# A change to a kernel

A Trainium2 kernel in raw Bass. Each change is traced through the code before it is run; then its result is given, and at the end why.

## The inputs

From the reference program:

~~~python
D_MODEL = 1024
BATCH = 1
SEQ = 256
DEPTH = 1
GRID_W = 64
CTX_LEN = 256
M_HEADS = 8
M_QK_DIM = 64
M_V_DIM = 128
M_QK = M_HEADS * M_QK_DIM
M_V = M_HEADS * M_V_DIM
M_CHUNK = 64
H_HEADS = 8
H_K_DIM = 128
H_V_DIM = 128
H_K = H_HEADS * H_K_DIM
H_V = H_HEADS * H_V_DIM
H_CHUNK = 16
FFN_HIDDEN = 2816
N_MOD = 9
EPS = 1e-6
PROJ_SIZES = (M_QK, M_QK, M_V, M_V, 2 * M_HEADS, 2 * M_HEADS,
              H_K, 2 * H_K, H_V, H_V, D_MODEL, D_MODEL)
DEPTH_2 = 2
D_FF = 2816
NSA_HEADS = 8
NSA_GROUPS = 2
NSA_HPG = NSA_HEADS // NSA_GROUPS
NSA_DH = 64
CMP_BLOCK = 32
CMP_STRIDE = 16
CMP_HIDDEN = 256
SEL_BLOCK = 64
SEL_TOPN = 16
WINDOW = 512
Q_BLOCK = 64
GLA_HEADS = 4
GLA_DK = 128
GLA_DV = 256
GLA_RANK = 16
GLA_TAU = 16.0
GLA_CHUNK = 64
REL_BUCKETS = 32
REL_MAX_DIST = 1024
NEG = -1e30
D_IN = sum(W_IN_SPLITS)
_drawn_inputs = setup_inputs
def setup_inputs(seed=0):
    out = dict(first_inputs(seed))
    for name, value in second_inputs(seed + 1).items():
        if name != "x":
            out[name + "_2"] = value
    return out
def setup_inputs(seed=0):
    import zlib
    import numpy as np
    out = dict(_drawn_inputs(seed))
    spreads = {}
    factors = {'mlstm_norm': 4.247,
     'hgrn_lb_logits': 5.844,
     'hgrn_norm': 2.743,
     'cmp_pos_k_2': 4.309,
     'gla_a_b_2': 2.905,
     'ffn2_norm': 3.015}
    for name, (base, spread) in spreads.items():
        noise = np.random.default_rng([zlib.crc32(name.encode()), seed]).standard_normal(out[name].shape)
        drawn = base * np.exp(spread * noise) if base else spread * noise
        out[name] = jnp.asarray(drawn.astype(out[name].dtype))
    for name, factor in factors.items():
        out[name] = (out[name] * factor).astype(out[name].dtype)
    return out
~~~

## The kernel

This version passes the check below. Parts that the changes do not touch are left out, as marked.

~~~python
import math
import numpy as np
import concourse.bass as bass
from concourse import mybir
from contextlib import ExitStack
F32 = mybir.dt.float32
F32R = mybir.dt.float32r
I32 = mybir.dt.int32
ALU = mybir.AluOpType
ACT = mybir.ActivationFunctionType
AX = mybir.AxisListType
P = 128
D = 1024
KD = D // P
S = 256
ST = S // P
F = 2816
FT = F // P
N = 512
CW = 4
FIRST = 16512
SLOTS = 4
# ... lines 23 to 28 left out
def build(nc, t, out):
    ctx = ExitStack()
    with ctx:
# ... lines 32 to 39 left out
        AT_XT = FIRST + 4 * SLOTS * CW * N
        AT_ARENA = AT_XT + 4 * KD * 2 * S
        def parts(name, at, *shape):
            return nc.alloc_sbuf_tensor_at(name, [P, *shape], F32R, offset=at)
# ... lines 44 to 70 left out
        gT = room(0, FT, 2 * S)
# ... lines 72 to 76 left out
        sum_c = [room(FT * 2 * S, 2, N), room(25600, 2, N)]
        xTl = room(13312, KD, 2 * S)
        xTl_r = parts("xT_low_parts", AT_ARENA + 4 * 13312, KD, 2 * S)
        high = parts("ring_high", AT_ARENA + 4 * 17408, SLOTS, CW * N)
# ... lines 81 to 86 stand in the diff
        cross = room(3072, 2, 2, S)
        both = room(4096, 2, 2, S)
# ... lines 89 to 99 left out
        Hm = room(10240, ST, D)
# ... lines 101 to 106 left out
        hTm_high, hTm_low = (parts(name, AT_ARENA + 4 * at, KD, S) for name, at in (("hTm_high", 17408), ("hTm_low", 19456)))
        hTx_high, hTx_low = (parts(name, AT_ARENA + 4 * at, KD, S) for name, at in (("hTx_high", 10240), ("hTx_low", 13312)))
        yTm_high, yTm_low = (parts(name, AT_ARENA + 4 * at, KD, S) for name, at in (("yTm_high", 6144), ("yTm_low", 8192)))
        part = room(4096, 4, N)
# ... lines 111 to 117 left out
        qh = room(12288, 4, S)
        QP = [room(10240 + 1024 * d, 4, S) for d in range(2)]
        KX = [room(13312 + 2048 * d, 2, 4, S) for d in range(2)]
# ... lines 121 to 130 left out
        rows = xn[:, :, :].rearrange("p a b -> p (a b)")
# ... lines 132 to 201 left out
        r2 = room(7168, ST, D)
        hT_high, hT_low = (parts(name, AT_ARENA + 4 * at, KD, S) for name, at in (("hT_high", 20080), ("hT_low", 22128)))
# ... lines 204 to 222 left out
        pair = [ctx.enter_context(nc.psum_tensor(f"pair{i}", [P, 2, N], F32)) for i in range(4)]
        bank = [pair[i // 2][:, i % 2, :] for i in range(8)]
        acc, trb, misc = bank[0:4], bank[4:6], bank[6:8]
        side = bank[2:4]
# ... lines 227 to 232 left out
        read = [sem(f"chunk_read{i}") for i in range(SLOTS)]
# ... lines 234 to 244 left out
        prod4_done = sem("wide_hidden")
        gh4_done = sem("wide_hidden_high")
# ... lines 247 to 253 left out
        evac = [sem(f"evacuated{i}") for i in range(4)]
        tr_full = sem("transposed")
        tr_out = sem("transposed_out")
# ... lines 257 to 289 left out
        hm_half = sem("matrix_memory_normed")
# ... lines 291 to 319 left out
        side_out = [sem(f"side_products_out{i}") for i in range(2)]
# ... lines 321 to 330 left out
        gm1_sig = sem("second_merge_gate_sigmoid")
# ... lines 332 to 354 left out
        dg_full = sem("diagonal_products")
        kx_done = sem("recurrence_keys")
# ... lines 357 to 366 left out
        class Count:
            def __init__(self):
                self.block = 0
                self.f = self.fstep = self.dn = self.full = self.turn = 0
                self.chunk = self.acc = self.tr = self.bc = self.resid = self.squares = self.sd = self.rstd = self.turned = self.split = self.seq = 0
                self.hn = self.y = self.d = self.e = self.g = self.a = self.p = 0
                self.raw = self.scaled = 0
# ... lines 374 to 380 stand in the diff
                return m
            return FIRST_MIX + layer * (MIX - len(PLAIN)) + sum(i not in PLAIN for i in range(m))
# ... lines 383 to 438 left out
        def _(pe):
            c = Count()
            owed = []
            def mm(o, l, r, start, stop, inc=None):
                m = pe.matmul(o, l, r, start=start, stop=stop)
                if inc is not None:
                    m.then_inc(inc, 1)
                elif owed:
                    m.then_inc(owed.pop(), 1)
            def chunk_wait(n, i=None, per=0):
                pe.wait_ge(loaded[n % SLOTS], up(16 * (n // SLOTS + 1), i, 16 * per))
# ... lines 450 to 554 left out
            def ffn(nt, raw=None, raw_next=False, double=False, bias=False):
# ... lines 556 to 598 left out
                def up_steps(j, f, steps):
                    for half, ks in steps:
                        if f == 0 and half == 0 and raw is None:
                            pe.wait_ge(x_split, c.split - (KD - max(ks.stop, 2) if nt == 4 else 2 - ks.start // 2))
                        o = pair[f % 2][:, half, :]
                        for k in ks:
                            wl, wh = weights(j, 2 * k + half, P)
                            last = half == 1 and k == KD - 1
# ... lines 607 to 618 left out
                def down_tile(j, i):
# ... lines 620 to 626 left out
                    pe.wait_ge(gl4_done if nt == 4 else g_done, c.f + fs[last_chunk] + 1)
# ... lines 628 to 634 stand in the diff
                            pe.wait_ge(prod4_done, c.f + FT)
                        wl, wh = weights(j, 2 * (f % 2) + n, N)
# ... lines 637 to 661 left out
            def down(nt, kt, src):
                for n in range(2):
                    for k in range(kt):
                        q = n * kt + k
                        ch = c.chunk + q // CW
                        if q % CW == 0:
                            chunk_wait(ch)
# ... lines 669 to 712 left out
            def flips(src, u, ready=None, value=None):
                if ready is not None:
                    pe.wait_ge(ready, value)
                for t_ in range(2):
                    if c.tr >= 4:
                        pe.wait_ge(tr_out, c.tr - 3)
                    for j in range(4):
                        m = pe.transpose(turn[c.tr % 4][:, j * P:(j + 1) * P],
                                         src[:, t_, (4 * u + j) * P:(4 * u + j + 1) * P], ident[:, :])
                    m.then_inc(tr_full, 1)
                    c.tr += 1
            def mlstm():
# ... lines 725 to 756 left out
                def values(h):
                    if h >= 1:
                        pe.wait_ge(h_done, h)
                    for d in range(2):
                        pe.wait_ge(pm_done, 2 * h + d + 1)
                        for tt in range(2):
                            keys = [n for n in range(4) if n >= 2 or (n <= tt if d == 0 else n >= tt)]
                            for n in keys:
                                m = pe.matmul(misc[d][:, tt * 129:(tt + 1) * 129],
# ... lines 766 to 788 stand in the diff
                    for i in range(4):
                        g, t_ = divmod(i, 2)
                        n, ts_ = c.acc + i, slice(t_ * P, (t_ + 1) * P)
                        if (part_, i) in between:
                            between[part_, i]()
                        if part_ == 0:
                            bank_wait(n)
                        if i == 0:
                            pe.wait_ge(tr_out, turned - 2 + 2 * part_)
                        for k in range(CW):
                            wl, wh = mix_weights(CW * (2 * part_ + g) + k, slice(0, N), t_ == 0)
                            k_, last = CW * part_ + k, part_ == 1 and k == CW - 1
                            whole = src[0][part_] if type(src[0]) is list else src[0]
                            mm3(acc[n % 4], whole[:, k_, ts_], src[1][:, k_, ts_], wl, wh, k_ == 0, last,
                                acc_full if last else None)
                        if t_:
                            owed.append(read[(c.chunk + 2 * part_ + g) % SLOTS])
                        if raw_next and part_ and i:
                            turn_raw("quad", i - 1, c.acc)
                c.acc += 4
                c.chunk += 4
                c.mix += 4
# ... lines 811 to 840 left out
            def level(hg, l, d):
# ... lines 842 to 845 left out
                if B < 64:
                    if 7 * hg + l:
                        pe.wait_ge(lv_p[d], 7 * hg + l)
                    for i in range(8):
                        st, hh = divmod(i, 4)
                        for half in range(2):
                            ks = slice(st * P + 64 * half, st * P + 64 * half + 64)
                            mm(b[64 * half:64 * half + 64, 64 * i:64 * i + 64], K[:, hh, ks], Q[:, hh, ks],
                               True, True, lv_a[d] if i == 7 and half else None)
                elif B == 64:
                    if hg:
                        pe.wait_ge(half_out, hg)
                    for i in range(8):
                        st, hh = divmod(i, 4)
# ... lines 860 to 862 left out
                else:
                    pe.wait_ge(lv_p[d], 7 * hg + 6)
                    for hh in range(4):
# ... lines 866 to 881 stand in the diff
                    pe.wait_ge(lv_g[d], 9 * hg + 9)
                for hh in range(4):
                    bank_wait(c.acc)
                    for st in range(2):
                        for d in range(2):
                            m = pe.matmul(acc[c.acc % 4][:, st * S:(st + 1) * S],
                                          KX[d][:, 1, hh, st * P:(st + 1) * P], QP[d][:, hh, :],
                                          start=d == 0, stop=d == 1)
                    m.then_inc(acc_full, 1)
# ... lines 891 to 903 stand in the diff
                            mm(acc[c.acc % 4][:, hh * P:(hh + 1) * P], src, vi[:, n, hh * P:(hh + 1) * P],
                               n == 0, n == 3, acc_full if n == 3 and hh == 3 else None)
                    c.acc += 1
            def hgrn():
                pe.wait_ge(permuted, 1)
                def beside(hg, l):
# ... lines 910 to 939 left out
            def bias_toeplitz():
                pe.wait_ge(bias_dma, 32)
                pe.matmul(bank[7][0:H, 0:RW], table, onehot, start=True, stop=True).then_inc(bias_rows, 1)
            def side_wait():
# ... lines 944 to 951 stand in the diff
                return ring_r[:, slot].rearrange("p a b -> p (a b)")[:, at], mix_high(len(mix_chunk) - 2, m)[:, at]
            def group_done():
                owed.append(read[(c.chunk + 1) % SLOTS])
                c.chunk += 2
                c.mix += 2
            def pre_bank():
                if c.pre >= 8:
                    pe.wait_ge(pre_out[c.pre % 8], c.pre // 8)
                c.pre += 1
                return bank[pre_of(c.pre - 1)]
            def pre_settled(banks):
                for n in range(c.pre - 8, c.pre):
# ... lines 964 to 970 stand in the diff
                for part in range(2):
                    if turned is not None:
# ... lines 973 to 979 stand in the diff
                               pre_full if k == KD - 1 else None)
                        if first and part == 0 and b is fs[0][0]:
                            first()
                    for b, ts_ in ts:
                        for k in range(CW * part, CW * part + CW):
                            wl, wh = mix_weights(k, slice(0, width), True)
                            mm3(b[:, 0:width], whole[:, k, ts_], rest[:, k, ts_], wl, wh, k == 0, k == KD - 1,
                                pre_full if k == KD - 1 else None)
                    if part == 0:
                        owed.append(read[c.chunk % SLOTS])
# ... lines 990 to 1001 stand in the diff
                        ts_ = slice(t_ * P, (t_ + 1) * P)
                        for k in range(CW * part, CW * part + CW):
                            wl, wh = mix_weights(k, slice(0, N), n == 0)
                            inc = None
                            if k == KD - 1:
                                inc = side_full
                            elif last and n and k == CW - 1:
                                inc = read[c.chunk % SLOTS]
                            mm3(b, src[0][:, k, ts_], src[1][:, k, ts_], wl, wh, k == 0, k == KD - 1, inc)
# ... lines 1011 to 1028 stand in the diff
                for ht in range(2):
# ... lines 1030 to 1110 left out
                def values(j):
                    if c.ns + j:
                        pe.wait_ge(ns_h, c.ns + j)
                    pe.wait_ge(ns_pa, 2 * (c.ns + j) + 2)
                    pe.wait_ge(ns_pb, 2 * (c.ns + j) + 2)
                    b = out_bank
                    for kind in range(2):
                        for g, f in enumerate(halves):
                            pe.matmul(b[f, 0:S], vsw[:, 0, kind * P + 64 * g:kind * P + 64 * g + 64],
                                      PT[:, g, kind * 384:kind * 384 + S], start=kind == 0, stop=False)
                    for g, f in enumerate(halves):
                        pe.matmul(b[f, 0:S], vcmp[:, g, :], PT[0:15, g, 768:1024], start=False, stop=False)
                    for kind in range(2):
                        for g, f in enumerate(halves):
                            m = pe.matmul(b[f, P:S], vsw[:, 1, kind * P + 64 * g:kind * P + 64 * g + 64],
                                          PT[:, g, kind * 384 + S:kind * 384 + 384], start=False, stop=kind == 1)
                    m.then_inc(ns_o, 1)
# ... lines 1128 to 1150 left out
            def layer():
                ffn(2, raw=("down", c.resid - 4), raw_next=True, double=not c.layer)
                mix_chunk.append(c.chunk)
                c.mix = 0
                c.split += 4
                c.layer += 1
# ... lines 1157 to 1169 stand in the diff
                pre_group((0,), (0, 1), 16, 280, 280)
                m = c.pre - 3
# ... lines 1172 to 1179 left out
                for n in range(4):
# ... lines 1181 to 1186 left out
                    for k in range(CW):
                        wl, wh = mix_weights(CW * g + k, slice(0, N), t_ == 0)
                        mm3(b, oaT_high[:, k, ts_], oaT_low(k)[:, ts_], wl, wh, k == 0, k == CW - 1,
                            side_full if k == CW - 1 else None)
                    c.side += 1
                    if t_:
                        owed.append(read[(c.chunk + g) % SLOTS])
                c.chunk += 2
                c.mix += 2
                pe.wait_ge(tr_out, c.tr)
                side_pair((hT_high, hT_low))
                c.y += 4
                side_pair((hT_high, hT_low), between=lambda: flips(y2, 0, y_done, c.y - 2))
                def sums_settled():
                    for n in (c.side - 2, c.side - 1):
                        pe.wait_ge(side_out[n % 2], n // 2 + 1)
                assert c.acc % 4 == 0
# ... lines 1204 to 1217 left out
        def _(act):
# ... lines 1219 to 1337 left out
            def split(b, j):
                ch = block_chunk[b] + j
                act.wait_ge(loaded[ch % SLOTS], 16 * (ch // SLOTS + 1))
                act.activation(high[:, ch % SLOTS, :],
                               ring[:, ch % SLOTS].rearrange("p a b -> p (a b)"), ACT.Copy).then_inc(high_ready, 1)
            def mix_split(l, m):
                ch = mix_chunk[l + 1] + m
                act.wait_ge(loaded[ch % SLOTS], 16 * (ch // SLOTS + 1))
                if l < 0 and m >= 3:
                    if m in (24, 25):
                        act.wait_ge(permuted, 1)
                    before = mix_chunk[0] + (m - 3 if m < 24 else 19 if m < 26 else m - 2 if m < 46 else max(43, m - 4))
                    act.wait_ge(read[before % SLOTS], before // SLOTS + 1)
                for half in (slice(0, 2 * N), slice(2 * N, 4 * N)):
                    act.activation(mix_high(l, m)[:, half], ring[:, ch % SLOTS].rearrange("p a b -> p (a b)")[:, half],
                                   ACT.Copy).then_inc(mix_high_ready, 1)
            def flips_high(dst, u, grid=False):
                for t_ in range(2):
                    act.wait_ge(tr_full, c.tr + 1)
                    o, src = turned_pair(dst, u, t_, turn[c.tr % 4], grid)
                    act.activation(o, src, ACT.Copy).then_inc(tr_high, 1)
                    c.tr += 1
            def ffn(nt, then_ffn=False, then_mix=None, raw=False, double=False):
                def root_take():
                    c.raw += 1
                    act.wait_ge(root_full, c.raw)
# ... lines 1364 to 1372 stand in the diff
                        act.wait_ge(prod4_done, f - 1)
                    act.activation(sil4[:, f % 2, :], pair[f % 2][:, 0, :], ACT.Silu).then_inc(sil4_done, 1)
                def cross_copy(f):
# ... lines 1376 to 1378 left out
                    act.activation(cross[:, f % 2, :, :], pair[f % 2][:, :, S:2 * S], ACT.Copy).then_inc(cross_done, 1)
                def gate(f):
# ... lines 1381 to 1387 left out
                    act.activation(sil2[:, f % 2, :], both[:, f % 2, 0, :], ACT.Silu).then_inc(sil_done, 1)
# ... lines 1389 to 1431 left out
            def mlstm():
# ... lines 1433 to 1475 left out
                def sides(last):
                    for n in (last - 1, last):
                        act.wait_ge(side_out[n % 2], n // 2 + 1)
                for s in range(H):
# ... lines 1480 to 1486 left out
                    if s == 5:
# ... lines 1488 to 1497 stand in the diff
                act.activation(ssq[:, :], ssq[:, :], ACT.Sqrt).then_inc(hn_sd, 1)
                mix_split(-1, 21)
                flips_high(hTm_high, 0)
                act.activation(grid_low[:, :, S:2 * S], xTl_r[:, :, S:2 * S], ACT.Copy).then_inc(ctx_kept, 1)
# ... lines 1502 to 1653 left out
            def attention():
# ... lines 1655 to 1661 left out
                def turned(j, g):
# ... lines 1663 to 1666 left out
                    act.activation(PT[0:15, g, 768:896], head_banks[g][0][0:15, 384:N], ACT.Copy).then_inc(ns_pa, 1)
                def output(j):
                    act.wait_ge(ns_o, c.ns + j + 1)
                    act.activation(oaT_high[:, j, :], out_bank[:, 0:S], ACT.Copy).then_inc(oa_high, 1)
# ... lines 1671 to 1683 left out
                def values(n):
                    g, t_ = divmod(n, 2)
                    side_take((vb[:, t_, g * N:(g + 1) * N], lambda b: b[:, :], ACT.Identity, rstd[:, t_:t_ + 1]))
                def sigmoid_rest(v, done):
                    for n in (c.side - 2, c.side - 1):
                        act.wait_ge(side_out[n % 2], n // 2 + 1)
# ... lines 1690 to 1698 left out
                def merge_gate_(n, dst, done):
                    g, t_ = divmod(n, 2)
                    side_take((dst[:, t_, g * N:(g + 1) * N], lambda b: b[:, :], ACT.Exp, minus_root[:, t_:t_ + 1]))
                    if n == 3:
                        sigmoid_rest(dst, done)
                def beside(s):
                    l = c.layer - 1
                    if s == 6:
                        act.wait_ge(rb_done, c.layer)
                    for i in range(2):
                        n = 2 * (s % 2) + i
                        if s != 6:
                            mix_split(l, 16 + 2 * s + i)
                        if s < 2:
                            values(n)
                        elif s < 4:
                            gate(n)
                        elif s < 6:
                            merge_gate_(n, y2, gm_sig)
                        else:
                            merge_gate_(n, r2, gm1_sig)
                        if s == 6:
                            mix_split(l, 16 + 2 * s + i)
                    if s == 1:
                        log_decays()
                    elif s == 4:
                        decays()
                    if s in (6, 7):
                        c.side += 2 if s == 6 else 1
# ... lines 1728 to 1736 left out
            def layer(l):
# ... lines 1738 to 1745 left out
                act.dma_start(gainC, t["ggain"][l:l + 1].to_broadcast([P, D])).then_inc(layer_in, 16)
# ... lines 1747 to 1762 stand in the diff
                for t_ in range(2):
# ... lines 1764 to 1767 left out
                act.activation(spare[:, :], ident[:, 0:1], ACT.Copy).then_inc(ga_exp, 1)
# ... lines 1769 to 1822 left out
        def _(dve):
# ... lines 1824 to 2000 left out
            def mix_low(l, m, halves=(0, 1)):
                slot = (mix_chunk[l + 1] + m) % SLOTS
                for n in halves:
                    half = slice(2 * n * N, 2 * (n + 1) * N)
                    dve.wait_ge(mix_high_ready, 2 * split_before(l, m) + n + 1)
                    w = ring[:, slot].rearrange("p a b -> p (a b)")[:, half]
                    dve.tensor_tensor(out=ring_r[:, slot].rearrange("p a b -> p (a b)")[:, half], in0=w,
                                      in1=mix_high(l, m)[:, half], op=ALU.subtract).then_inc(mix_low_ready, 1)
            def flips_low(high_, low_, u, grid=False):
                for t_ in range(2):
# ... lines 2011 to 2014 left out
                    dve.tensor_tensor(out=o, in0=src, in1=h, op=ALU.subtract).then_inc(tr_out, 1)
                    c.tr += 1
            def ffn(nt, update, then_ffn=False, then_mix=None, raw=False, double=False, bias=False, double_next=False):
# ... lines 2018 to 2028 left out
                def product_wide(f):
                    dve.wait_ge(sil4_done, f + 1)
                    dve.tensor_tensor(out=gT[:, f, :], in0=sil4[:, f % 2, :], in1=pair[f % 2][:, 1, :],
# ... lines 2032 to 2038 stand in the diff
                    dve.tensor_tensor(out=both[:, f % 2, :, :], in0=pair[f % 2][:, :, 0:S], in1=cross[:, f % 2, :, :],
# ... lines 2040 to 2278 left out
            def hgrn():
# ... lines 2280 to 2342 left out
                for hg in range(2):
# ... lines 2344 to 2350 left out
                    for d in range(2):
                        mix_low(-1, 28 + 8 * hg + 2 * d)
                        for j in range(4):
                            h = 4 * hg + j
# ... lines 2355 to 2361 stand in the diff
                        step(ins)
                        dve.tensor_tensor(out=QP[d], in0=qh, in1=FX[d][:, 0], op=ALU.mult).then_inc(lv_g[d], 1)
# ... lines 2364 to 2370 left out
                    for l in range(LEVELS):
                        for d in range(2):
                            update(hg, l, d)
                            if l < 6:
# ... lines 2375 to 2381 stand in the diff
                            mix_low(-1, LOWS[hg][l])
# ... lines 2383 to 2396 left out
                for tt in range(2):
                    b = acc[c.acc % 4]
                    ins = normed(1, tt, lambda hh, cols: b[:, hh * P:(hh + 1) * P])
                    ins.then_inc(evac[c.acc % 4], 1)
                    dve.wait_ge(evac[c.acc % 4], c.acc // 4 + 1)
                    c.acc += 1
                dve.memset(spare[:, :], 0.0).then_inc(hx_half, 1)
            def merge_second():
# ... lines 2405 to 2409 left out
                for g in range(2):
                    for t_ in range(2):
# ... lines 2412 to 2416 left out
                        dve.wait_ge(evac[n % 4], n // 4 + 1)
# ... lines 2418 to 2453 left out
            def compress_part(x):
                pre_give(lambda b: dve.tensor_copy(cmp_part[:, x, :], b[:, 0:S]))
# ... lines 2456 to 2459 left out
            def attention(l):
                def maxima(j, g):
                    h = PAIRS * g + j
                    if g == 0:
                        dve.wait_ge(ns_s, c.ns + j + 1)
                    if c.ns + j:
                        dve.wait_ge(ns_t, 2 * (c.ns + j - 1) + g + 1)
                    L = Lb[:, g, :]
                    for i, (lo, hi) in enumerate(SEGMENTS):
                        tt = i % 2
                        if i < 4:
                            src = head_banks[g][i // 2][:, (P if tt else 0):(P + S if tt else P)]
                            b = TB[:, h, 0 if tt else P:S]
                        else:
                            src = head_banks[g][0][:, 384 + 16 * tt:384 + 16 * tt + hi - lo]
                            b = TB[:, h, (31 if tt else 159):S:16]
                        ins = dve.tensor_tensor_reduce(L[:, lo:hi], src, b, 1.0, MASK_FLOOR, ALU.add, ALU.max,
                                                       mx[:, g, i:i + 1])
                    step(ins)
                    dve.tensor_scalar(mx[:, g, :], mx[:, g, :], -1.0, None, ALU.mult).then_inc(ns_m, 1)
# ... lines 2480 to 2525 left out
                def collect_far():
# ... lines 2527 to 2536 left out
                    dve.wait_ge(side_out[c.side % 2], c.side // 2)
# ... lines 2538 to 2571 left out
                def output_low(j):
                    dve.wait_ge(oa_high, c.ns + j + 1)
                    dve.tensor_tensor(out=oaT_low(j), in0=out_bank[:, 0:S], in1=oaT_high[:, j, :],
                                      op=ALU.subtract).then_inc(ns_h, 1)
                for j in range(PAIRS):
                    if j:
                        output_low(j - 1)
                    for g in range(2):
                        maxima(j, g)
                    if j == PAIRS - 1:
                        near_operands()
                    for g in range(2):
                        scale(j, g)
                    beside(2 * j)
# ... lines 2586 to 2590 left out
            def layer(l):
# ... lines 2592 to 2598 stand in the diff
                dve.wait_ge(mix_root_out, c.layer)
                def rooted_take(dst, rows=P, scale=1.0):
                    pre_give(lambda b: dve.scalar_tensor_tensor(out=dst, in0=b[0:rows, 0:S], scalar=scale,
                                                                in1=rootM[0:rows, :], op0=ALU.mult, op1=ALU.mult))
                for x in range(2):
                    def blocks(b):
                        step(dve.tensor_tensor(out=kk_rooted[:, x, :], in0=b[:, 0:S], in1=rootM, op=ALU.mult))
                        for g in range(2):
                            for half in range(2):
                                f = slice(64 * half, 64 * half + 64)
                                src = kk_rooted[64 * g:64 * g + 64, x, 16 * half:16 * half + 240]
                                ins = dve.tensor_tensor(out=KK[f, x, :, 15 * g:15 * g + 15],
                                                        in0=src.rearrange("p (c l) -> p l c", l=16),
                                                        in1=pos[f, x, :].unsqueeze(2).to_broadcast([64, 16, 15]),
# ... lines 2613 to 2632 stand in the diff
                mix_low(l, 13)
                pre_give(lambda b: dve.tensor_copy(kcT[:, 0:15], b[:, 0:15]))
                c.pre += 1
# ... lines 2636 to 2673 left out
                step(normed(0))
                normed(1).then_inc(hn_out, 1)
                c.hn += 1
                branch(1)
                mix_low(l, 32)
                branch(2)
                flips_low(hT_high, hT_low, 0)
                flips_low(hT_high, hT_low, 1)
                branch(3)
                mix_low(l, 33)
                for n in (c.side - 2, c.side - 1):
                    dve.wait_ge(side_out[n % 2], n // 2 + 1)
                def merged(n):
                    g, t_ = divmod(n, 2)
                    part = merge[:, n, :]
                    cols = slice(g * N, (g + 1) * N)
                    dve.wait_ge(gm1_sig, l + 1)
                    side_give(lambda b: dve.tensor_tensor(out=part, in0=b[:, :], in1=r2[:, t_, cols], op=ALU.mult))
                    m = c.side - 1
                    dve.wait_ge(side_out[m % 2], m // 2 + 1)
# ... lines 2694 to 2817 left out
def groups_of(w, col_lists):
    k = w.shape[0] // P
    for cols in col_lists:
        g = np.zeros((P, k, N), np.float32)
        g[:, :, :len(cols)] = w[:, cols].reshape(k, P, len(cols)).transpose(1, 0, 2)
        yield g
def kernel(**inputs):
# ... lines 2825 to 2828 left out
    tiles = []
    def add(w, col_lists):
        for g in groups_of(w, col_lists):
            tiles.extend(g[:, k] for k in range(g.shape[1]))
# ... lines 2833 to 2835 left out
        for part in range(2):
# ... lines 2837 to 2851 left out
        for of, i in order:
# ... lines 2853 to 2872 left out
    WI = np.cumsum([0, 512, 768, 24, 512, 512, D, 16, D, 2 * D])
    QA, KV, GA, QB, KB, VB, AL, RB, GM = WI[:9]
    head_pairs = np.concatenate([np.concatenate([h * 64 + r(64), (h + 4) * 64 + r(64)]) for h in range(4)])
    for l in range(2):
        w2 = v["w_in_2"][l]
        def ffn(a, b, c_):
# ... lines 2879 to 2891 stand in the diff
        add(v["w_branch_gla_2"][l], halves)
# ... lines 2893 to 2896 left out
    for n, at in enumerate((I0, I0 + 8, F0, F0 + 8)):
# ... lines 2898 to 2944 left out
~~~

## The check

Each version is built for the chip and then run in the instruction-level simulator with its race detector on. The run must end, and the outputs must be finite and agree with the reference within bounds. A version can fail by a data race, a semaphore race, a deadlock, NaN or inf, wrong values, a read of memory that it has not written, or a refusal by the build. The simulator fills memory that was never written with NaN and refuses most reads of bytes that still belong to an earlier tile.

## Change 1, to the kernel above

~~~diff
--- before.py
+++ after.py
@@ -81,6 +81,12 @@
         AT_XN = AT_ARENA + 4 * ARENA + 4 * 2 * ST * D
         gh4 = parts("g_high_wide", AT_XN, 2, 2 * S)
         gl4 = parts("g_low_wide", AT_XN + 4 * D, 2, 2 * S)
+        gh4_last = parts("g_high_wide_last", AT_ARENA + 4 * 13312, 2 * S)
+        gl4_last = parts("g_low_wide_last", AT_ARENA + 4 * 13824, 2 * S)
+        def wide_hidden(f):
+            if f == FT - 1:
+                return gh4_last[:, :], gl4_last[:, :]
+            return gh4[:, f % 2, :], gl4[:, f % 2, :]
         gf = room(0, 2, S)
         gh2 = parts("g_high", AT_ARENA + 4 * 1024, 4, S)
         gl2 = parts("g_low", AT_ARENA + 4 * 2048, 4, S)
@@ -374,7 +380,7 @@
                 self.lf = self.ns = self.layer = self.at = self.mod = self.side = self.glo = self.mix = self.trh = self.pre = 0
         block_chunk = []
         mix_chunk = []
-        PLAIN = (4, 5, 8, 9)
+        PLAIN = (3, 5, 7, 9)
         MIX, FIRST_MIX = 40, 52
         def split_before(layer, m):
             if layer < 0:
@@ -628,7 +634,7 @@
                     passes = [(f, t_, n) for f in fs for n in range(2) for t_ in range(nt)] if not last_chunk else \
                              [(f, t_, n) for n in range(2) for t_ in range(nt) for f in fs]
                     for f, t_, n in passes:
-                        gh, gl = (gh4[:, f % 2, :], gl4[:, f % 2, :]) if nt == 4 else (gh2[:, f % 4, :], gl2[:, f % 4, :])
+                        gh, gl = wide_hidden(f) if nt == 4 else (gh2[:, f % 4, :], gl2[:, f % 4, :])
                         if not last_chunk and f == fs[1] and (n, t_) == (0, 0):
                             pe.wait_ge(gl4_done if nt == 4 else g_done, c.f + f + 1)
                         if nt == 4 and f == 0 and n == 1 and t_ == 0:
@@ -766,23 +772,26 @@
                                               Pm[d][:, n, tt * P:(tt + 1) * P], va[:, n, h, :],
                                               start=n == keys[0], stop=n == keys[-1])
                     m.then_inc(pv_full, 1)
+                def first_values():
+                    for n in (c.side - 2, c.side - 1):
+                        pe.wait_ge(side_out[n % 2], n // 2 + 1)
+                    values(0)
                 pre_settled((0, 1, 4, 5, 6))
                 for s in range(H):
                     if s >= 2:
                         values(s - 1)
                     if s % 2 == 0:
                         scores(s)
-                    if s == 1:
-                        for n in (c.side - 2, c.side - 1):
-                            pe.wait_ge(side_out[n % 2], n // 2 + 1)
-                        values(0)
-                    side_pair(both, (2, 3) if s in (0, 2) else (0, 1), last=s != 1)
+                    side_pair(both, (2, 3) if s in (0, 2) else (0, 1), last=s != 1, early=first_values if s == 1 else None)
                 values(H - 1)
                 side_pair(both, between=lambda: flips(Hm, 0, hm_half, 1))
                 pe.wait_ge(p_done, 2 * H)
-                for n in (c.side - 2, c.side - 1):
-                    pe.wait_ge(side_out[n % 2], n // 2 + 1)
-                quad((hTm_high, hTm_low), {(0, 2): lambda: flips(Hm, 1, hm_half, 2)})
+                def second_flips():
+                    for n in (c.side - 2, c.side - 1):
+                        pe.wait_ge(side_out[n % 2], n // 2 + 1)
+                    flips(Hm, 1, hm_half, 2)
+                assert c.acc % 4 == 0
+                quad((hTm_high, hTm_low), {(0, 2): second_flips})
             def quad(src, between, raw_next=False):
                 turned = c.tr + 2
                 for part_ in range(2):
@@ -866,16 +875,17 @@
                         mm(b[:, hh * P:(hh + 1) * P], K[:, hh, d * P:(d + 1) * P], Q[:, hh, P - d * P:S - d * P],
                            True, True, lv_a[d] if hh == 3 else None)
             def diagonal(hg):
-                pe.wait_ge(kx_done, 2 * hg + 2)
                 if hg:
                     pe.wait_ge(dg_out, hg)
-                for i in range(8):
-                    st, hh = divmod(i, 4)
-                    for half in range(2):
-                        ks = slice(st * P + 64 * half, st * P + 64 * half + 64)
-                        for d in range(2):
-                            mm(bank[6][64 * half:64 * half + 64, 64 * i:64 * i + 64], KX[d][:, 0, hh, ks], qh[:, hh, ks],
-                               d == 0, d == 1, dg_full if d and i == 7 and half else None)
+                for hh in range(4):
+                    pe.wait_ge(kx_done, 5 * hg + 2 + hh)
+                    for st in range(2):
+                        at = 64 * (4 * st + hh)
+                        for half in range(2):
+                            ks = slice(st * P + 64 * half, st * P + 64 * half + 64)
+                            for d in range(2):
+                                mm(bank[6][64 * half:64 * half + 64, at:at + 64], KX[d][:, 0, hh, ks], qh[:, hh, ks],
+                                   d == 0, d == 1, dg_full if d and hh == 3 and st and half else None)
             def context(hg):
                 pe.wait_ge(cx_done, hg + 1)
                 for d in range(2):
@@ -891,13 +901,14 @@
                     c.acc += 1
             def head_values(hg):
                 pe.wait_ge(pl_done, hg + 1)
-                for n in range(c.at, c.at + 4):
-                    pe.wait_ge(evac[n % 4], n // 4 + 1)
                 for tt in range(2):
                     if hg and tt:
                         flips(Hx, 0, hx_half, 1)
                     bank_wait(c.acc)
                     for hh in range(4):
+                        m = c.at + hh
+                        if tt == 0:
+                            pe.wait_ge(evac[m % 4], m // 4 + 1)
                         for n in range(4):
                             at = slice(hh * S + tt * P, hh * S + tt * P + P)
                             src = Pl[:, hh, n, tt * P:(tt + 1) * P] if n < 2 else Pc[:, n - 2, at]
@@ -944,8 +955,8 @@
                 if c.side >= 2:
                     pe.wait_ge(side_out[c.side % 2], c.side // 2)
                 return side[c.side % 2]
-            def mix_weights(k, cols, wait):
-                m, slot = c.mix + k // CW, (c.chunk + k // CW) % SLOTS
+            def mix_weights(k, cols, wait, apart=1):
+                m, slot = c.mix + k // CW * apart, (c.chunk + k // CW * apart) % SLOTS
                 if wait and k % 2 == 0:
                     pe.wait_ge(mix_low_ready, 2 * split_before(len(mix_chunk) - 2, m) + k % CW // 2 + 1)
                 at = slice(k % CW * N + cols.start, k % CW * N + cols.stop)
@@ -964,7 +975,7 @@
                     if pre_of(n) in banks:
                         pe.wait_ge(pre_out[n % 8], n // 8 + 1)
             def pre_group(features, tokens=(), rows=P, cols=None, width=N, x=None, span=S, turned=None, between=None,
-                          first=None):
+                          first=None, beside=None):
                 whole, rest = x or x_parts
                 fs = [(pre_bank(), j * P if cols is None else cols) for j in features]
                 ts = [(pre_bank(), slice(t_ * P, (t_ + 1) * P)) for t_ in tokens]
@@ -973,7 +984,7 @@
                         pe.wait_ge(x_split, turned - (0 if part else 2 if span == S else CW))
                     for b, at in fs:
                         for k in range(CW * part, CW * part + CW):
-                            wl, wh = mix_weights(k, slice(at, at + rows), True)
+                            wl, wh = mix_weights(k, slice(at, at + rows), True, 2 if beside else 1)
                             mm(b[0:rows, 0:span], wl, whole[:, k, 0:span], k == 0, False)
                             mm(b[0:rows, 0:span], wh, rest[:, k, 0:span], False, False)
                             mm(b[0:rows, 0:span], wh, whole[:, k, 0:span], False, k == KD - 1,
@@ -990,12 +1001,26 @@
                         if between:
                             pe.wait_ge(x_split, turned)
                             between()
-                group_done()
-            def side_pair(src, tiles=(0, 1), last=True, between=None):
+                        if beside is not None:
+                            index = c.pre
+                            cmp_bank = pre_bank()
+                            compress(beside, 0, cmp_bank)
+                if beside is None:
+                    group_done()
+                    return None
+                owed.append(read[(c.chunk + 2) % SLOTS])
+                compress(beside, 1, cmp_bank)
+                owed.append(read[(c.chunk + 3) % SLOTS])
+                c.chunk += 4
+                c.mix += 4
+                return index
+            def side_pair(src, tiles=(0, 1), last=True, between=None, early=None):
                 for part in range(2):
                     for n, t_ in enumerate(tiles):
                         if between and part and n:
                             between()
+                        if early and not part and n:
+                            early()
                         b = side[(c.side + n) % 2]
                         if part == 0 and c.side + n >= 2:
                             pe.wait_ge(side_out[(c.side + n) % 2], (c.side + n) // 2)
@@ -1011,18 +1036,14 @@
                 if last:
                     group_done()
                 c.side += 2
-            def compress(x):
-                b = pre_bank()
-                for l in range(16):
-                    ch = c.chunk + l // 8
-                    if l % 8 == 0:
-                        chunk_wait(ch)
+            def compress(x, part, b):
+                ch = c.chunk + 1 + 2 * part
+                chunk_wait(ch)
+                for l in range(8 * part, 8 * part + 8):
                     g = slice(32 * (l % 4), 32 * (l % 4) + 32)
                     inc = pre_full if l == 15 else read[ch % SLOTS] if l == 7 else None
                     mm(b[g, 0:S], KK[:, x, l, :],
                        ring[:, ch % SLOTS, l // 2 % CW, (l % 2) * S:(l % 2 + 1) * S], l < 4, l >= 12, inc)
-                group_done()
-                return c.pre - 1
             def compress_sum(x, m):
                 pe.wait_ge(pre_out[m % 8], m // 8 + 1)
                 b = pre_bank()
@@ -1157,13 +1178,11 @@
                 at = c.resid - 4
                 pre_group(range(4), turned=c.split, between=mix_root_row, first=lambda: turn_raw("down", 3, at))
                 pe.wait_ge(mix_root_out, c.layer)
-                pre_group(range(4))
                 pe.wait_ge(layer_in, LAYER * c.layer)
                 pe.wait_ge(layer_masks, 16)
-                first = compress(0)
-                pre_group(range(4))
+                first = pre_group(range(4), beside=0)
+                second = pre_group(range(4), beside=1)
                 compress_sum(0, first)
-                second = compress(1)
                 pre_group(range(4))
                 key_out()
                 compress_sum(1, second)
@@ -1364,9 +1383,9 @@
                     act.activation(rootB, bank[5][:, 0:S], ACT.Copy).then_inc(root_out, 1)
                 def hidden_high(f):
                     act.wait_ge(prod4_done, f + 1)
-                    if f >= 2:
+                    if 2 <= f < FT - 1:
                         act.wait_ge(g4_read, f - 1)
-                    act.activation(gh4[:, f % 2, :], gT[:, f, :], ACT.Copy).then_inc(gh4_done, 1)
+                    act.activation(wide_hidden(f)[0], gT[:, f, :], ACT.Copy).then_inc(gh4_done, 1)
                 def gate_wide(f):
                     act.wait_ge(up4_full, f + 1)
                     if f >= 2:
@@ -1488,10 +1507,12 @@
                         sides(11)
                         act.activation(om, om, ACT.Sigmoid).then_inc(hn_gate, 1)
                     if s == 7:
+                        mix_split(-1, 2 * s + 5)
                         sides(15)
                         act.activation(gmx, gmx, ACT.Sigmoid).then_inc(merge_gate, 1)
                         act.activation(grid_high[:, :, S:2 * S], xT_r[:, :, S:2 * S], ACT.Copy).then_inc(ctx_kept, 1)
-                    mix_split(-1, 2 * s + 5)
+                    else:
+                        mix_split(-1, 2 * s + 5)
                 mix_split(-1, 20)
                 head_squares(H - 1)
                 act.wait_ge(hn_var, 1)
@@ -1747,16 +1768,16 @@
                 mix_split(l, 2)
                 act.wait_ge(mix_root_full, c.layer)
                 act.activation(rootM, bank[5][:, 0:S], ACT.Copy).then_inc(mix_root_out, 1)
-                mix_split(l, 3)
+                mix_split(l, 4)
                 mix_split(l, 6)
-                mix_split(l, 7)
+                mix_split(l, 8)
                 mix_split(l, 10)
-                c.pre += 13
+                mix_split(l, 11)
+                c.pre += 14
                 compress_act(0)
-                mix_split(l, 11)
                 mix_split(l, 12)
                 mix_split(l, 13)
-                c.pre += 6
+                c.pre += 5
                 compress_act(1)
                 mix_split(l, 14)
                 c.pre += 1
@@ -2032,7 +2053,7 @@
                                       op=ALU.mult).then_inc(prod4_done, 1)
                 def hidden_low(f):
                     dve.wait_ge(gh4_done, f + 1)
-                    dve.tensor_tensor(out=gl4[:, f % 2, :], in0=gT[:, f, :], in1=gh4[:, f % 2, :],
+                    dve.tensor_tensor(out=wide_hidden(f)[1], in0=gT[:, f, :], in1=wide_hidden(f)[0],
                                       op=ALU.subtract).then_inc(gl4_done, 1)
                 def both_sum(f):
                     dve.wait_ge(cross_done, c.f + f + 1)
@@ -2355,7 +2376,7 @@
                             dve.wait_ge(evac[c.acc % 4], c.acc // 4 + 1)
                             k, f = KX[d][:, :, j, :], FX[d][:, :, j, :]
                             keys = dve.tensor_scalar(k, k, omlb[:, d, h:h + 1], None, ALU.mult)
-                            if j == 3:
+                            if d or j == 3:
                                 keys.then_inc(kx_done, 1)
                             ins = dve.tensor_scalar(f, f, omlb[:, d, h:h + 1], lb[:, d, h:h + 1], ALU.mult, ALU.add)
                             c.acc += 1
@@ -2375,7 +2396,7 @@
                                 collect(hg, l, d)
                         if l == 0:
                             mix_low(-1, 31 + 8 * hg)
-                        if l == 3:
+                        if l == 1:
                             context_keys(1).then_inc(cx_done, 1)
                         beside(hg, l)
                         if l in LOWS[hg]:
@@ -2592,7 +2613,6 @@
                 c.layer += 1
                 ffn(2, rooted, then_mix=l, raw=True, double=l == 0)
                 mix_low(l, 2)
-                mix_low(l, 3)
                 dve.memset(KK[:, :, :, 30:32], 0.0)
                 step(dve.memset(Lb[:, :, 768:800], 0.0))
                 dve.wait_ge(layer_in, LAYER * c.layer)
@@ -2613,20 +2633,21 @@
                                                         op=ALU.add)
                         return ins
                     pre_give(blocks)
+                mix_low(l, 4)
                 for j in range(2):
                     rooted_take(kk[:, j, :])
-                mix_low(l, 6)
                 for j in range(4):
                     rooted_take(qa[:, j, :], scale=64 ** -0.5)
+                mix_low(l, 6)
                 compress_part(0)
-                mix_low(l, 7)
-                mix_low(l, 10)
+                mix_low(l, 8)
                 for j in range(4):
                     rooted_take(qhL[:, j, :], scale=128 ** -0.5)
+                compress_part(1)
                 c.pre += 1
+                mix_low(l, 10)
+                mix_low(l, 11)
                 compress_hid(0)
-                compress_part(1)
-                mix_low(l, 11)
                 mix_low(l, 12)
                 for j in range(4):
                     rooted_take(khL[:, j, :])
@@ -2879,13 +2900,15 @@
             add_ffn(np.concatenate([v[a][l], v[b][l]], 1), v[c_][l], 2)
         ffn("ffn1_w_gate_2", "ffn1_w_up_2", "ffn1_w_down_2")
         kv = [KV + n * P + r(P) for n in range(6)]
-        def add_w1(name):
+        def add_beside(cols, name):
             w1 = v[name][l].reshape(2, 16, 64, S).transpose(0, 2, 1, 3).reshape(P, KD, N)
-            tiles.extend(w1[:, k] for k in range(KD))
-        add(w2, [np.concatenate([kv[0], kv[1], kv[2], kv[4]]), QA + head_pairs])
-        add_w1("cmp_k_w1_2")
-        add(w2, [QB + r(N)])
-        add_w1("cmp_v_w1_2")
+            for g in groups_of(w2, [cols]):
+                for part in range(2):
+                    for of in (g, w1):
+                        tiles.extend(of[:, k] for k in range(CW * part, CW * part + CW))
+        add(w2, [np.concatenate([kv[0], kv[1], kv[2], kv[4]])])
+        add_beside(QA + head_pairs, "cmp_k_w1_2")
+        add_beside(QB + r(N), "cmp_v_w1_2")
         add(w2, [KB + r(N), np.concatenate([kv[3], kv[5], GA + r(24), AL + r(16)]), VB + r(N), VB + N + r(N),
                  RB + r(N), RB + N + r(N), GM + r(N), GM + N + r(N), GM + D + r(N), GM + D + N + r(N)])
         add(v["w_branch_nsa_2"][l][head_pairs], halves)
~~~

### Trace

1. The hunks in order.
 - `gh4_last`/`gl4_last`: new F32R aliases at arena words 13312 and 13824; `wide_hidden(f)` picks them for f = 21.
 - `PLAIN` becomes (3, 5, 7, 9): chunks of a layer's mix that are not split.
 - `down_tile` reads through `wide_hidden`.
 - mlstm: `first_values` moves into `side_pair(early=...)`; `second_flips` takes over the side waits before `quad`.
 - `diagonal`: loop by head, `kx_done` thresholds `5*hg+2+hh`, bank 6.
 - `head_values`: the `evac` wait is made per head.
 - `mix_weights(apart)`: stride between the two chunks of a group.
 - `pre_group(beside)`: compression work interleaved with features; `compress(x, part, b)`; `read` increments; `c.chunk += 4`.
 - PE `layer`: new group order.
 - ACT: `hidden_high` wait and target, `mix_split` order, `c.pre` skips.
 - DVE: `hidden_low`, `kx_done` increments, `context_keys(1)` at l = 1, `mix_low` order, takes reordered.
 - Host: `add_beside` reorders the tiles.

2. Wide hidden aliases. `xTl` spans words 13312..17407; the new pair covers 13312..14335, two blocks of x low parts. Does a write meet an up matmul reading `xTl`? `hidden_high(21)` waits `prod4_done` 22; `product_wide(21)` waits `sil4_done` 22; `gate_wide(21)` waits `up4_full` 22, which comes after the last up matmul. The Trainium skill states that MATMULs complete in program order, so the write follows every up read. `hidden_low(21)` waits `gh4_done` 22. The dropped `g4_read` wait guarded slot 21%2, which f = 21 no longer uses. Later rewriting of `xTl` is in left-out lines.

3. mlstm. With `early`, `values(0)` is issued at s = 1 between the two tiles of part 0. It uses `misc` banks 6, 7, and the side waits name the previous pair's two products, since `c.side` grows only at the end. At that point tile n = 0 has already waited its own bank, and `early` runs before tile 1. Both waits are on earlier values, so they can be met. `second_flips` runs at part 0, i = 2, before `acc[2]` takes its product; banks 2, 3 are the side banks, and `assert c.acc % 4 == 0` fixes which tiles use them. Tiles 0, 1 use banks 0, 1. This closes.

4. `kx_done`. Per hg, d = 0 gives one increment at j = 3 and d = 1 gives four: five. For hg = 0 the waits are 2, 3, 4, 5; for hg = 1 they are 7, 8, 9, 10. Head hh needs the d = 1 key of j = hh, which brings the count to 2+hh. The d = 0 keys are all covered by the first increment. `dg_full` sits on hh = 3, st = 1, half = 1, d = 1, the last matmul. The `head_values` wait for head hh precedes its first matmul at tt = 0, and tt = 1 comes later on the same queue. For `context_keys(1)` at l = 1 the body is left out.

5. Host layout against chunk numbers. The key/value group fills m = 0, 1. `add_beside(QA, k_w1)` gives m = 2: QA k 0..3, m = 3: w1 0..3, m = 4: QA k 4..7, m = 5: w1 4..7. The query-B call gives 6, 7, 8, 9 likewise. `PLAIN` = (3, 5, 7, 9) matches. `compress` uses `ch = c.chunk + 1 + 2*part`: with `c.mix` = 2 these are m = 3 and 5, and l = 8*part.. picks tile l//2%4 = 0..3. Correct.

6. Pre-bank numbers. PE: 0-3 kv, 4-7 QA, 8 compress 0, 9-12 QB, 13 compress 1, 14 sum 0, 15-18 KB, 19 key_out, 20 sum 1. ACT skips 14 and takes index 14, then skips 5 and reaches 20. DVE: two blocks, two kk, four qa, part 0 at 8, four qhL at 9-12, part 1 at 13, skip 14. They agree.

7. Do the feature weights reach m = 4 in the first interleaved group? The group is called as `pre_group(range(4), beside=0)`. The line is
 `wl, wh = mix_weights(k, slice(at, at + rows), True, 2 if beside else 1)`.
 With `beside` = 0 the expression is false, so `apart` = 1. The neighbouring tests use `beside is not None` and `beside is None`, for which 0 counts as present. So compression is issued and `c.chunk += 4` happens, but the stride is one chunk.
 For part 1, k = 4: `m = c.mix + 4//4*1` = 3 and slot = (c.chunk+1)%4. That slot holds w1 of the keys, unsplit. The correct chunk is m = 4 in slot (c.chunk+2)%4. For `beside` = 1, apart = 2, m = 8: correct.

8. Does a wait hang there? `split_before(l, 3)` counts three split chunks (0, 1, 2); `split_before(l, 4)` counts the same three because 3 is plain. So the wait is for the split of m = 4, which ACT and DVE perform independently. It is met, with no deadlock.

9. What protects slot (c.chunk+1)%4 during these reads? In part 0, after the features, `compress(0, 0, cmp_bank)` runs l = 0..7, and at l = 7 `inc = read[ch % SLOTS]` with ch = c.chunk+1. That increment tells the ring loader that the slot is free for chunk c.chunk+5, which is m = 7. Only afterwards does PE issue part 1: four features times k = 4..7, each reading `ring_r[:, slot]` of the same slot. Those reads follow the release, so DMA writes of chunk c.chunk+5 can land under them.

10. Could the loader be held by another release? The load of c.chunk+4 goes to the slot of m = 2, whose `read` is owed and popped by the first compress matmul, also before part 1. The slot of m = 3 is plain, so no split of it has to be awaited. The only later order on PE is the `mix_low_ready` wait, which orders m = 4's split before the reads and does not order the refill of c.chunk+5 after them. The loader's own lines are left out, but a `read` increment marks the end of the slot's use. No printed wait puts the refill behind part 1.

11. Values. Even with no overlap, four QA products would contract x blocks 4..7 with compression weights in the low-part operand, and the high part comes from whatever `mix_high(l, 3)` names. The low operand would be full-size w1 values, so attention queries would be wrong. That shows only when outputs are compared.

12. Forecast. The certain defect is the false test on `beside` = 0. Its first effect is PE reading a ring slot already handed back by `read`, unordered with the DMA that refills it; the race detector should meet this during the run. Wrong queries come second, at the final comparison. The aliases of step 2 and the counters of steps 4 and 6 hold on the printed lines.

Verdict before the run: it fails with a data race (chance of passing: 3 in 100).

### Result

The version read memory that it had not written, or went out of bounds.

~~~text
RuntimeError: Attempt to read data for sbuf tensor ring_parts_49 (id: 9) accessed memory that's potentially conflicting with
  - ring (line 33, 
~~~

## Trying a fix

Step 7 found it. `ring_parts_49` is likely what `ring_r` names, since the feature products read it. With `beside` = 0 they read the slot of m = 3, a plain chunk loaded as `ring`, whose low parts were never written. The message is cut after `line 33`.

~~~diff
--- before.py
+++ after.py
@@ -985,5 +985,5 @@
                     for b, at in fs:
                         for k in range(CW * part, CW * part + CW):
-                            wl, wh = mix_weights(k, slice(at, at + rows), True, 2 if beside else 1)
+                            wl, wh = mix_weights(k, slice(at, at + rows), True, 1 if beside is None else 2)
                             mm(b[0:rows, 0:span], wl, whole[:, k, 0:span], k == 0, False)
                             mm(b[0:rows, 0:span], wh, rest[:, k, 0:span], False, False)
~~~

Both interleaved groups now take their second feature chunk two places on: m = 4 and m = 8, each split and awaited, while `compress` alone reads m = 3, 5, 7 and 9. The releases of four slots per group then follow the last reads, and no count changes. The risk left is a second fault behind the first, in the left-out loader, in `mix_high`, or in the earlier `context_keys(1)` and the new aliases. Chance of passing: 88 in 100.

The patched version passed the check.

The run confirms that the changed test is enough for the check to pass; the patched version was not run on a chip. The patch cures the fault: in the first interleaved group the features of part 1 take m = 4. It adds no wait and gives up no overlap or part of the change. The definition of `ring_r` is left out, so the tensor behind that name was inferred and marked as likely. No other printed test of `beside` needs mending.

## Why change 1 failed

The deciding rule comes from the stated check: most reads under another name of bytes that still belong to one tensor are refused, those of these feature products among them. A chunk must therefore have its low parts written through `ring_r` before `mix_weights` returns them.

Before the change, the two chunks of a feature group were neighbours and neither was in `PLAIN`, so `mix_low` wrote both, and the compression had a group of its own.

The name conflict itself concerns only the checker. A chip would still be harmed by the code's own arithmetic, because the `QA` queries would contract with compression weights (not run).

The trace in hindsight. Step 7 found the faulty expression, but steps 11 and 12 ranked its effects wrongly. Step 11 wrote "That shows only when outputs are compared", which assumes that any loaded bytes may be read under either name.

The code shows two names over the slot: `compress` reads `ring[:, ch % SLOTS, ...]`, while `mix_weights` returns `ring_r[:, slot]`. Among the printed lines `mix_low` alone writes `ring_r`, and no `mix_low(l, 3)` remains after the change. The refusal therefore needs no refill, whereas the race of step 9, on which the verdict rests, does.

That race follows from the printed order, since `read` at l = 7 precedes the part 1 reads of the same slot, provided that the loader, whose lines are left out, waits for nothing later. No run shows it. The same edit removes it: in the patched version part 1 reads slot `(c.chunk + 2) % SLOTS`, whose `read` is appended only after the features.

To carry over. When an optional index can be 0, check every test of it for truth against `is None`. If a wrong index reaches a buffer with two names, check which name last wrote those bytes before ranking a race or wrong values first.
